# A change to a kernel

A Trainium2 kernel in raw Bass for eight cores. Each change is traced through the code before it is run; then its result is given, and at the end why.

## The inputs

From the reference program:

~~~python
D_MODEL = 4096
BATCH = 4
SEQ = 2048
DEPTH = 1
ATTN_WIDTH = D_MODEL // 2
CONV_WIDTH = D_MODEL - ATTN_WIDTH
MIX_WIDTH = ATTN_WIDTH + CONV_WIDTH
HEAD_DIM = 128
V_HEAD_DIM = 2 * HEAD_DIM
N_DIFF_HEADS = ATTN_WIDTH // V_HEAD_DIM
CONV_GROUP = 128
N_CONV_GROUPS = CONV_WIDTH // CONV_GROUP
CONV_TAPS = 31
ROPE_THETA = 500000.0
ROPE_DIM = HEAD_DIM // 4
D_FF = -(-8 * D_MODEL // (3 * 256)) * 256
Q_BLOCK = 128
Q_COLS = N_DIFF_HEADS * 2 * HEAD_DIM
K_COLS = N_DIFF_HEADS * 2 * HEAD_DIM
V_COLS = N_DIFF_HEADS * V_HEAD_DIM
GLU_COLS = 2 * CONV_WIDTH
N_IN = Q_COLS + K_COLS + V_COLS + GLU_COLS
DEEPNORM_ALPHA = (2 * DEPTH) ** 0.25
DEEPNORM_BETA = (8 * DEPTH) ** -0.25
LN_EPS = 1e-5
MAX_POS_OFFSET = 1024
kernel_name = 'hybrid_diffattn_conformer_deepnorm'
def setup_inputs(seed: int = 0) -> dict:
    key = jax.random.key(seed)
    ks = jax.random.split(key, 24)
    f32 = jnp.float32
    L, D, F = DEPTH, D_MODEL, D_FF
    def nrm(k, shape, scale):
        return jax.random.normal(k, shape, f32) * scale
    x = nrm(ks[0], (BATCH, SEQ, D), 1.0)
    offset = jax.random.randint(ks[1], (BATCH, 1), 0, MAX_POS_OFFSET, dtype=jnp.int32)
    positions = offset + jnp.arange(SEQ, dtype=jnp.int32)[None, :]
    w_in = nrm(ks[2], (L, D, N_IN), D ** -0.5)
    b_glu = nrm(ks[3], (L, GLU_COLS), 0.02)
    conv_w = nrm(ks[4], (L, CONV_TAPS, CONV_WIDTH), CONV_TAPS ** -0.5)
    conv_b = nrm(ks[5], (L, CONV_WIDTH), 0.02)
    conv_ln_g = 1.0 + nrm(ks[6], (L, CONV_WIDTH), 0.02)
    conv_ln_b = nrm(ks[7], (L, CONV_WIDTH), 0.02)
    lam_q1 = nrm(ks[8], (L, HEAD_DIM), 0.1)
    lam_k1 = nrm(ks[9], (L, HEAD_DIM), 0.1)
    lam_q2 = nrm(ks[10], (L, HEAD_DIM), 0.1)
    lam_k2 = nrm(ks[11], (L, HEAD_DIM), 0.1)
    subln_g = 1.0 + nrm(ks[12], (L, V_HEAD_DIM), 0.02)
    w_o = nrm(ks[13], (L, MIX_WIDTH, D), MIX_WIDTH ** -0.5 * DEEPNORM_BETA)
    ln1_g = 1.0 + nrm(ks[14], (L, D), 0.02)
    ln1_b = nrm(ks[15], (L, D), 0.02)
    w_gate = nrm(ks[16], (L, D, F), D ** -0.5)
    w_up = nrm(ks[17], (L, D, F), D ** -0.5)
    w_down = nrm(ks[18], (L, F, D), F ** -0.5 * DEEPNORM_BETA)
    ln2_g = 1.0 + nrm(ks[19], (L, D), 0.02)
    ln2_b = nrm(ks[20], (L, D), 0.02)
    return {'x': x, 'positions': positions, 'w_in': w_in, 'b_glu': b_glu,
            'conv_w': conv_w, 'conv_b': conv_b, 'conv_ln_g': conv_ln_g, 'conv_ln_b': conv_ln_b,
            'lam_q1': lam_q1, 'lam_k1': lam_k1, 'lam_q2': lam_q2, 'lam_k2': lam_k2,
            'subln_g': subln_g, 'w_o': w_o, 'ln1_g': ln1_g, 'ln1_b': ln1_b,
            'w_gate': w_gate, 'w_up': w_up, 'w_down': w_down, 'ln2_g': ln2_g, 'ln2_b': ln2_b}
~~~

## The kernel

This version passes the check below. Parts that the changes do not touch are left out, as marked.

~~~python
import itertools
import math
import numpy as np
import concourse.bass as bass
import concourse.mybir as mybir
from concourse.bass_utils import run_bass_kernel_spmd
F32 = mybir.dt.float32
BF16 = mybir.dt.bfloat16
I32 = mybir.dt.int32
AF = mybir.ActivationFunctionType
ALU = mybir.AluOpType
AX = mybir.AxisListType
D = 4096
S = 2048
B = 4
TA = 1088
TB = S - TA
# ... lines 18 to 24 stand in the diff
SM_SCALE = 128.0 ** -0.5
NEG = -1.0e30
W_Q = 0
W_K = 16
W_V = 32
W_A = 48
W_G = 64
W_O = 80
# ... lines 33 to 39 stand in the diff
C_CLNG = C_CONVB + 16
C_CLNB = C_CLNG + 16
C_LN1G = C_CLNB + 16
C_LN1B = C_LN1G + 32
C_LN2G = C_LN1B + 32
C_LN2B = C_LN2G + 32
C_INVF = C_LN2B + 32
# ... lines 47 to 52 left out
class Buf:
    __slots__ = ("name", "writer", "readers", "sem", "cnt", "tw", "tr", "we")
    def __init__(self, name):
        self.name = name
        self.writer = None
        self.readers = []
# ... lines 59 to 63 left out
class SemPool:
# ... lines 65 to 70 left out
    def get(self):
        if self.i == len(self.sems):
            self.sems.append(self.nc.alloc_semaphore(name=f"s{self.i}"))
        s = self.sems[self.i]
        self.i += 1
        return s
COMPUTE = ("pe", "act", "dve", "pool")
class Prog:
    def __init__(self, nc, pool):
# ... lines 80 to 83 left out
        self.esem = {e: pool.get() for e in COMPUTE}
        self.ecnt = {e: 0 for e in COMPUTE}
        self.waited = {e: {} for e in self.eng}
# ... lines 87 to 89 left out
        self.dq = {}
        self.nid = 0
    def buf(self, name, dma=False):
        b = Buf(f"{name}#{self.nid}")
        self.nid += 1
        if dma:
            b.sem = self.sempool.get()
            self.dmabufs.append(b)
        return b
    def _waits(self, eng, toks):
# ... lines 100 to 104 left out
        for t in toks:
            if t is None:
                continue
            key, sem, val, src = t
# ... lines 109 to 132 left out
    def ready(self, reads, writes, eng="pe"):
# ... lines 134 to 139 left out
    def _time(self, eng, reads, writes, cost):
        t0 = max(self.clock[eng], self.ready(reads, writes, eng))
        t1 = t0 + cost
# ... lines 143 to 149 left out
    def op(self, eng, fn, reads=(), writes=(), cost=0.2):
        toks = self._deps(reads, writes)
        waits = self._waits(eng, toks)
        self.ecnt[eng] += 1
        tok = ("e_" + eng, self.esem[eng], self.ecnt[eng], eng)
        self.q[eng].append((waits, [fn], (self.esem[eng], 1)))
        self._time(eng, reads, writes, cost)
        self._update(tok, reads, writes)
# ... lines 158 to 166 left out
    def dma(self, queue, fns, reads, writes, owner, nbytes=0, extra=()):
        toks = self._deps(reads, writes) + list(extra)
        waits = self._waits(queue, toks)
        owner.cnt += 16 * len(fns)
        tok = ("d_" + owner.name, owner.sem, owner.cnt, "dma")
        self.q[queue].append((waits, list(fns), (owner.sem, 16)))
        t0 = max(self.clock[queue], self.ready(reads, writes, queue))
        self.clock[queue] = t0 + 0.1 * len(fns)
        if queue == "pool":
# ... lines 176 to 183 stand in the diff
        for b in writes:
            b.tw = t1
            b.tr = 0.0
            b.we = "dma"
        self._update(tok, reads, writes)
    def barrier(self):
        toks = self.snapshot()
        for e in self.eng:
            self.pending[e] = list(toks)
    def fence(self, targets, toks=None):
        toks = self.snapshot() if toks is None else toks
        for e in targets:
            self.pending[e] = self.pending[e] + list(toks)
    def replay(self, name, e):
        for waits, fns, inc in self.q[name]:
            for sem, val in waits:
                e.wait_ge(sem, val)
            for fn in fns:
                ins = fn(e)
                ins.then_inc(inc[0], inc[1])
        for sem, val in self._waits(name, []):
            e.wait_ge(sem, val)
def mmc(n):
    return max(64.0, n / 2.4 + 2.5) * 1e-3
def dvc(n):
    return (150.0 + 1.042 * n) * 1e-3
def acc_(n):
    return (190.0 + 0.834 * n) * 1e-3
class Mem:
# ... lines 213 to 217 left out
    def at(self, name, shape, dt, off):
        n = int(np.prod(shape[1:])) * (2 if dt == BF16 else 4)
        assert off + n <= self.top, (self.tag, name, off, n, self.top)
        return self.nc.alloc_sbuf_tensor_at(self.tag + name, list(shape), dt, offset=off), (off + n + 31) // 32 * 32
    def new(self, name, shape, dt):
        t, self.cur = self.at(name, shape, dt, self.cur)
        return t
def build_variant(nc, P, env, kind):
    tag = "ab"[kind]
    T = TB if kind else TA
    XN = XB0 if kind else TA
    XO = TA - XB0 if kind else 0
    Q0 = TA if kind else 0
    KEYS = S if kind else TA
    G = T // 2
# ... lines 233 to 239 stand in the diff
    IDENT = M.new("ident", [128, 128], BF16)
    MASK = M.new("mask", [128, 128], BF16)
    ONESF = M.new("onesf", [128, 128], F32)
    ONESC = M.new("onesc", [128, 128], BF16)
    G8 = M.new("g8", [128, 256], F32)
    LAMC = M.new("lamc", [128, 2], F32)
    AG1 = M.new("ag1", [128, 32], F32)
    AB1 = M.new("ab1", [128, 32], F32)
    EPSC = M.new("epsc", [128, 1], F32)
    SETb = P.buf("setup")
    KR = [CSTb, SETb]
    SLOT0 = M.cur
    SL = [M.at(f"sl{i}", [128, 4096], BF16, SLOT0 + 8192 * i)[0] for i in range(8)]
    SLh = [[P.buf(f"sl{i}{h}", dma=True) for h in range(2)] for i in range(8)]
# ... lines 254 to 259 stand in the diff
    BKb = [P.buf(f"bk{i}") for i in range(8)]
    class Ring:
        def __init__(self, ids):
            self.ids = list(ids)
            self.i = 0
        def peek(self):
            return self.ids[self.i % len(self.ids)]
        def next(self):
            r = self.ids[self.i % len(self.ids)]
            self.i += 1
            return r
    ringsl = Ring(range(4))
    ringgl = Ring(range(4, 8))
    def slot_half(s, half, widx, src_half=None):
        sh = half if src_half is None else src_half
        P.dma("pool", [lambda e: e.dma_start(out=SL[s][:, half * 2048:(half + 1) * 2048],
                                             in_=wst[widx * 128:(widx + 1) * 128, sh * 2048:(sh + 1) * 2048])],
              reads=[], writes=[SLh[s][half]], owner=SLh[s][half], nbytes=128 * 8192)
    def load_slot(widx, ring=ringsl):
        s = ring.next()
        for half in range(2):
            slot_half(s, half, widx)
        return s
# ... lines 283 to 324 left out
    up = [SLh[i][h] for i in range(4) for h in range(2)]
    def sop(eng, fn, reads=(), writes=(), cost=1.2):
        P.op(eng, fn, reads=[CSTb, TMPb, SCRb] + list(reads), writes=[SCRb, SETb] + up + list(writes), cost=cost)
# ... lines 328 to 376 left out
    class Job:
# ... lines 378 to 383 left out
        def part(self, k0, k1):
# ... lines 385 to 390 left out
            def fn(e):
                for kc in range(k0, k1):
                    ins = e.matmul(bk[0:self.rows, 0:self.n], lhsT=self.lhs(kc), rhs=self.rhs(kc), start=(kc == 0), stop=(kc == 31))
                return ins
            rd = [XTg[g] for g in range(k0 // 4, (k1 + 3) // 4)]
# ... lines 396 to 411 left out
    def splits(n, c0=0):
# ... lines 413 to 439 left out
        co, si = CO[:, x0:x0 + n], SI[:, x0:x0 + n]
# ... lines 441 to 453 left out
    def qk(wbase, o, dram, dlist, chunks, CO, SI, cb, scale, ring, first=None, part=None):
# ... lines 455 to 480 left out
    def vpanel(h, tiles, ring, kmaj=False):
        slots = [load_slot(W_V + 2 * h + k) for k in range(2)]
# ... lines 483 to 529 left out
    def glu(g, slots=None, done=()):
        if slots is None:
            slots = (load_slot(W_A + g, ringgl), load_slot(W_G + g, ringgl))
        for ci, (c0, n) in enumerate(gchunks):
# ... lines 534 to 552 left out
        for _ in range(4):
# ... lines 554 to 557 left out
        for ci, (c0, n) in enumerate(gchunks):
# ... lines 559 to 563 left out
        if sum(2 for _ in js) >= 8:
            break
    for _ in kmajor([j for q in js for j in q[2:]]):
        pass
    for g, ci, jg, ja in js:
        c0, n = gchunks[ci]
        glu_evac(g, c0, n, ja.bank, jg.bank)
    for g in range(2):
        for _ in glu(g, gs[g], pre_done[g]):
# ... lines 573 to 594 left out
        for _ in ogen:
# ... lines 596 to 602 left out
        for _ in glu(g):
            pump()
    ringp1.ids = [0, 1, 5, 6, 7] if kind else [0, 1]
# ... lines 606 to 616 left out
    SQ = [None] * 2
# ... lines 618 to 631 left out
    gview = lambda ap: ap.rearrange("p (c w) -> p c w", c=NCH)
    glslots = [SLh[i][h] for i in range(4, 8) for h in range(2)]
    def conv_ln():
        SB = [[2, 3], [6, 7]] if NCH == 2 else [[2], [4]]
        QB = [4, 5] if NCH == 2 else [3]
# ... lines 637 to 644 left out
            def fn(e):
                for c in range(NCH):
                    e.matmul(BK[sb[c]][:, 0:CW], lhsT=ONESC[:, :], rhs=CV[:, g, c * CW:(c + 1) * CW], start=(g == 0), stop=(g == 15))
                for c in range(NCH):
                    ins = e.matmul(BK[QB[c]][:, 0:CW], lhsT=ONESC[:, :], rhs=SQ[x][:, c * CW:(c + 1) * CW], start=(g == 0), stop=(g == 15))
                return ins
# ... lines 651 to 704 left out
    QTH = [p2.new(f"qth{i}", [128, 2, T], BF16) for i in range(2)]
    KTH = [p2.new(f"kth{i}", [128, 2, KEYS], BF16) for i in range(2)]
    VH = [p2.new(f"vh{i}", [128, NKT, 256], BF16) for i in range(2)]
    MST = [p2.new(f"mst{i}", [128, 2, T], BF16) for i in range(2)]
    ON = [p2.new(f"on{i}", [128, 256], BF16) for i in range(2)]
# ... lines 710 to 712 left out
    PT = [p2.new(f"pt{i}", [128, 4, 128], BF16) for i in range(2)]
# ... lines 714 to 716 left out
    PR_ = [p3.new(f"pr{i}", [128, 512], BF16) for i in range(NP_)]
# ... lines 718 to 729 left out
    BT, BO = 6, 7
# ... lines 731 to 757 left out
    class Step:
# ... lines 759 to 780 left out
                    def fn(e, m=m):
                        ins = e.matmul(BK[bk + m][0:nq, 0:w], lhsT=QTH[x][:, m, self.q0:self.q0 + nq], rhs=KTH[x][:, m, c0:c0 + w],
                                       start=True, stop=not diag)
                        if diag:
                            dw = self.kend - self.dk0
                            off = self.qs - self.dk0
                            ins = e.matmul(BK[bk + m][0:nq, self.dk0 - c0:self.kend - c0], lhsT=IDENT[:, off:off + nq], rhs=MASK[:, 0:dw],
                                           start=False, stop=True)
                        return ins
# ... lines 790 to 846 left out
        def tr(self, ci):
# ... lines 848 to 852 left out
            def emit():
                def fn(e):
                    for j in range(nj):
                        kw = min(128, w - 128 * j)
                        ins = e.matmul(BK[BT][0:kw, j * 128:j * 128 + nq], lhsT=PR_[pr][0:nq, j * 128:j * 128 + kw], rhs=IDENT[0:nq, 0:nq],
                                       start=True, stop=True)
                    return ins
                P.op("pe", fn, reads=rd, writes=wr, cost=nj * 0.081)
            return rd, wr, emit
        def trout(self, ci):
            nq = self.nq
            c0, w = self.chunks[ci]
# ... lines 865 to 869 left out
            src = BK[BT][0:kw, 0:nj * 128].rearrange("p (j q) -> p j q", j=nj)[:, :, 0:nq]
            P.op("act", lambda e: e.activation(out=PT[pt][0:kw, 0:nj, 0:nq], in_=src, func=AF.Copy),
                 reads=[BKb[BT]], writes=[PTb[pt]], cost=acc_(nj * nq))
        def pv(self, ci):
            x, nq = self.x, self.nq
            c0, w = self.chunks[ci]
# ... lines 876 to 879 left out
            rd, wr = [PTb[pt], VHb[x]], [BKb[BO]]
            def emit():
                def fn(e):
                    for j in range(nj):
                        kw = min(128, w - 128 * j)
                        ins = e.matmul(BK[BO][0:nq, 0:256], lhsT=PT[pt][0:kw, j, 0:nq], rhs=VH[x][0:kw, c0 // 128 + j, :],
                                       start=(ci == 0 and j == 0), stop=(lastc and j == nj - 1))
                    return ins
# ... lines 888 to 908 left out
        def ot(self):
            nq, y = self.nq, self.y
            rd, wr = [ONb[y]] + KR, [BKb[BT]]
            def emit():
                def fn(e):
                    for c in range(2):
                        ins = e.matmul(BK[BT][:, c * 128:c * 128 + nq], lhsT=ON[y][0:nq, c * 128:(c + 1) * 128], rhs=IDENT[0:nq, 0:nq],
                                       start=True, stop=True)
                    return ins
                P.op("pe", fn, reads=rd, writes=wr, cost=0.162)
            return rd, wr, emit
        def otout(self):
            nq, y, z = self.nq, self.y, self.h % 2
            src = BK[BT][:, 0:256].rearrange("p (c q) -> p c q", c=2)[:, :, 0:nq]
# ... lines 923 to 930 left out
    def attention():
# ... lines 932 to 941 left out
        while slot < len(work) or comb or trq or pvq or norm or otq or facs:
# ... lines 943 to 994 left out
                if n == 1 and len(comb) <= 4:
                    break
            if fa:
                for f in fa[1][2]:
                    f()
                comb += [(fa[0], c) for c in range(len(fa[0].chunks))]
# ... lines 1001 to 1010 stand in the diff
    xres_src = xto.rearrange("(c p) t -> p c t", p=128)
    def mix_load(half, gi, over=()):
# ... lines 1013 to 1020 stand in the diff
        s = None
        for dc in range(32):
            if dc % 2 == 0:
                s = ringsl.next()
            hh = dc % 2
            slot_half(s, hh, W_O + dc, half)
            if first:
                x = dc % 2
                P.dma("sp", [lambda e, x=x, dc=dc: e.dma_start(out=XR[x][:, :], in_=xres_src[:, dc, XO + tsl.start:XO + tsl.stop])], reads=[], writes=[XRb[x]], owner=XRb[x],
                      nbytes=512 * G)
            banks = [units.next() for _ in range(NCH)] if first else None
            u = None if first else units.next()
# ... lines 1033 to 1044 stand in the diff
                    cs = slice(c * CW, (c + 1) * CW)
                    P.op("dve", lambda e, x=x, cs=cs, out=out, dc=dc: e.scalar_tensor_tensor(out=ACC[:, dc, cs], in0=XR[x][:, cs], scalar=ALPHA, in1=out,
                                                                                      op0=ALU.mult, op1=ALU.add),
                         reads=[XRb[x]] + ob, writes=[ACCb[dc]], cost=dvc(CW))
# ... lines 1049 to 1055 stand in the diff
            self.bufs = [BKb[b] for b in banks]
            self.ap = PS[:, 512 * banks[0]:512 * (banks[-1] + 1)].rearrange("p (c w) -> p c w", c=NCH)[:, :, 0:CW]
        def mm(self, c):
            return BK[self.banks[c]][:, 0:CW]
    class Units:
        def __init__(self, groups):
            self.u = [Unit(g) for g in groups]
            self.i = 0
            self.pin = set()
        def next(self):
            while True:
                k = self.i % len(self.u)
                self.i += 1
                if k not in self.pin:
                    return self.u[k]
    def wo_pre():
        mix_load(1, 0, RTb + STGb + VSTb + [COSPb if kind else COSb])
        yield from wo_half(0, 1, ringp1, XRESP, XRESPb, True)
# ... lines 1074 to 1089 left out
    def weave(gen):
        for ms in gen:
# ... lines 1092 to 1110 left out
            rd, wr, emit = ms
# ... lines 1112 to 1122 left out
    if kind:
        while fill_step():
            pass
        ringp1.ids = list(range(8))
        for _ in vpanel(7, own_v, ringp1, kmaj=True):
            pass
        first = [load_slot(W_K + i) for i in range(4)]
        for _ in load_x(xtp, 1024):
            pass
        for _ in qk(W_K, 0, kts, KD[0], prev_k, COSP, SINP, COSPb, 1.0, ringp1, first):
            pass
        done.add(("pk", 0))
        ringp1.ids = [0, 1]
        fl[0] = itertools.chain(prev_items(), wo_pre())
        nxt[0] = None
    att_fence[0] = P.snapshot()
    P.fence(("act", "dve"), att_fence[0])
# ... lines 1140 to 1311 stand in the diff
    dr = lambda n, s, dt, kind: nc.dram_tensor(n, s, dt, kind=kind).ap()
    env = dict(
        wst=dr("wst", [NSLOT * 128, 4096], F32, "ExternalInput"),
        xto=dr("xto", [D, TA], F32, "ExternalInput"),
        xtp=dr("xtp", [D, XB0], F32, "ExternalInput"),
        posb=dr("posb", [128, S], I32, "ExternalInput"),
        cst=dr("cst", [128, NCST], F32, "ExternalInput"),
        tmp=dr("tmp", [128, NTMP], F32, "ExternalInput"),
        kind=dr("kind", [1, 16], I32, "ExternalInput"),
        yt=dr("yt", [D, TA], F32, "ExternalOutput"),
        qts=dr("qts", [2, 1024, TA], BF16, "Internal"),
# ... lines 1323 to 1328 stand in the diff
    pool = SemPool(nc)
    progs = []
    for kind in range(2):
        pool.rewind()
        P = Prog(nc, pool)
        build_variant(nc, P, env, kind)
        progs.append(P)
    flag = env["kind"]
# ... lines 1337 to 1343 left out
    with nc.Block() as block:
        @block.tensor
        def _(e):
            run(e, "pe")
        @block.scalar
        def _(e):
            run(e, "act")
        @block.vector
        def _(e):
            run(e, "dve")
        @block.gpsimd
        def _(e):
            run(e, "pool")
        @block.sync
        def _(e):
            run(e, "sp")
    return nc
def build_wstream(w_in, w_o, w_gate, w_up, w_down):
    wst = np.empty((NSLOT, 128, 4096), dtype=np.float32)
    def put_x(base, W, col0):
        Pn = W[:, col0:col0 + 256].reshape(32, 128, 256)
        for kq in range(2):
            wst[base + kq] = Pn[kq * 16:(kq + 1) * 16].transpose(1, 0, 2).reshape(128, 4096)
    def put_s(idx, W, cols):
        wst[idx] = W[:, cols].reshape(32, 128, 128).transpose(1, 0, 2).reshape(128, 4096)
# ... lines 1369 to 1376 left out
    for h in range(8):
        put_x(W_V + 2 * h, w_in, 4096 + 256 * h)
    for g in range(16):
        put_s(W_A + g, w_in, slice(6144 + 128 * g, 6144 + 128 * (g + 1)))
        put_s(W_G + g, w_in, slice(8192 + 128 * g, 8192 + 128 * (g + 1)))
    for dc in range(32):
        put_s(W_O + dc, w_o, slice(128 * dc, 128 * (dc + 1)))
# ... lines 1384 to 1390 stand in the diff
def prep_inputs(inp):
    g = lambda n: np.asarray(inp[n][0])
    x = np.asarray(inp["x"], dtype=np.float32)
    pos = np.asarray(inp["positions"]).astype(np.int32)
    wst = build_wstream(g("w_in"), g("w_o"), g("w_gate"), g("w_up"), g("w_down"))
    cst = np.zeros((128, NCST), dtype=np.float32)
    cst[:, C_BGLU:C_BGLU + 32] = col32(g("b_glu"))
    cst[:, C_CONVW:C_CONVW + 496] = g("conv_w").reshape(31, 16, 128).transpose(2, 1, 0).reshape(128, 496)
    for c, n, w in ((C_CONVB, "conv_b", 16), (C_CLNG, "conv_ln_g", 16), (C_CLNB, "conv_ln_b", 16), (C_LN1G, "ln1_g", 32), (C_LN1B, "ln1_b", 32),
                    (C_LN2G, "ln2_g", 32), (C_LN2B, "ln2_b", 32)):
# ... lines 1401 to 1406 left out
    for k, nm in enumerate(("lam_q1", "lam_k1", "lam_q2", "lam_k2")):
# ... lines 1408 to 1433 left out
~~~

## The check

Each version is built for the chip and then run in the instruction-level simulator with its race detector on. The run must end, and the outputs must be finite and agree with the reference within bounds. A version can fail by a data race, a semaphore race, a deadlock, NaN or inf, wrong values, a read of memory that it has not written, or a refusal by the build. The simulator fills memory that was never written with NaN and refuses most reads of bytes that still belong to an earlier tile. The race detector takes semaphore waits and drains, with what follows from them, as order. Queue order serves between TensorE's matmuls and transposes, except in the row-tile case below; on another engine it does not order a compute instruction's write after an earlier compute instruction's read, whatever the distance. It also counts as data races, when nothing orders them, two engines on one PSUM bank and 32-partition quadrant, reads included; two matmuls from different row tiles of one tiling mode into one bank and quadrant; and two Pool instructions in which different Q7 cores both read or both write the same 16 partitions, the cores being counted from each operand's start partition. A wait on an engine's compute instruction covers its earlier compute instructions. Most reads of SBUF or PSUM bytes last written under another tensor's name are refused, padding included.

## Change 1, to the kernel above

~~~diff
--- before.py
+++ after.py
@@ -18,7 +18,10 @@
 XB0 = 1024
 DFF = 11008
 NFB = DFF // 128
-FBG = 4
+KS = 4
+KL = 14
+NS = (NFB - KL) // KS
+NP1 = 8
 ALPHA = 2.0 ** 0.25
 LAMBDA_INIT = 0.8 - 0.6 * math.exp(0.0)
 EPS = 1e-5
@@ -33,7 +36,8 @@
 W_GT = 112
 W_UP = 112 + NFB
 W_DW = 112 + 2 * NFB
-NSLOT = 112 + 3 * NFB
+W_DL = W_DW + 4 * NS
+NSLOT = W_DL + 16
 C_BGLU = 0
 C_CONVW = C_BGLU + 32
 C_CONVB = C_CONVW + 16 * 31
@@ -176,8 +180,8 @@
             d = max(self.dq.get(queue, 0.0), t0) + nbytes / 315e3
             t1 = d + 2.0
         else:
-            d = max(self.dq.get(queue, 0.0), t0) + nbytes / 150e3
-            t1 = d + 5.0
+            d = max(self.dq.get(queue, 0.0), t0) + nbytes / 200e3
+            t1 = d + 3.0
         self.dq[queue] = d
         for b in reads:
             b.tr = max(b.tr, t1)
@@ -233,7 +237,7 @@
     NCH = 1 if G <= 512 else 2
     CW = G // NCH
     wst, xto, xtp, posb, cst, tmp, yt = (env[k] for k in ("wst", "xto", "xtp", "posb", "cst", "tmp", "yt"))
-    kts, qts, vsd, cvd, mts, PS = (env[k] for k in ("kts", "qts", "vsd", "cvd", "mts", "PS"))
+    kts, qts, vsd, cvd, mts, hsd, rsd, PS = (env[k] for k in ("kts", "qts", "vsd", "cvd", "mts", "hsd", "rsd", "PS"))
     M = Mem(nc, tag, (nc.sbuf_base + 63) // 64 * 64, nc.sbuf_top)
     CST = M.new("cst", [128, NCST], F32)
     CSTb = P.buf("cst", dma=True)
@@ -254,6 +258,7 @@
     XOFF = SLOT0 + 8 * 8192
     XSZ = max(32 * XN * 2, 32 * G * 4)
     ROFF = XOFF + XSZ
+    assert XOFF + 32 * T * 4 <= nc.sbuf_top and 32 * T * 4 <= XSZ + 64 * G * 2 + 8192
     XT, xe = M.at("xt", [128, 32, XN], BF16, XOFF)
     XTg = [P.buf(f"xt{k}", dma=True) for k in range(8)]
     BK = [PS[:, 512 * i:512 * (i + 1)] for i in range(8)]
@@ -1001,10 +1006,10 @@
             if cur and ci == len(st.chunks) - 1:
                 facs = (st, st.factors())
             slot += 1
-    MH, f0 = M.at("mh", [128, 32, G], BF16, ROFF)
+    HB = [M.at(f"hb{i}", [128, 32, G], BF16, ROFF + 64 * G * i)[0] for i in range(2)]
     ACC, _ = M.at("acc", [128, 32, G], F32, XOFF)
-    MHb = [P.buf(f"mh{k}") for k in range(32)]
-    MHd = P.buf("mhd", dma=True)
+    HBb = [[P.buf(f"hb{i}{k}") for k in range(32)] for i in range(2)]
+    MHd = [P.buf("mhd", dma=True) for _ in range(2)]
     ACCb = [P.buf(f"acc{i}") for i in range(32)]
     XRESPb = [P.buf("xresp", dma=True) for _ in range(2)]
     mpos = lambda kc: (kc - 16) % 32
@@ -1013,8 +1018,8 @@
         tsl = slice(gi * G, (gi + 1) * G)
         k0 = 16 * half
         rd = MTC[gi] if half else MTA
-        P.dma("sp", [lambda e, q=q: e.dma_start(out=MH[:, mpos(k0 + 4 * q):mpos(k0 + 4 * q) + 4, :], in_=mts[k0 + 4 * q:k0 + 4 * q + 4, :, tsl].rearrange("c p t -> p c t"))
-                     for q in range(4)], reads=rd, writes=[MHb[mpos(k)] for k in range(k0, k0 + 16)] + list(over), owner=MHd, nbytes=16 * 256 * G)
+        P.dma("sp", [lambda e, q=q: e.dma_start(out=HB[gi][:, mpos(k0 + 4 * q):mpos(k0 + 4 * q) + 4, :], in_=mts[k0 + 4 * q:k0 + 4 * q + 4, :, tsl].rearrange("c p t -> p c t"))
+                     for q in range(4)], reads=rd, writes=[HBb[gi][mpos(k)] for k in range(k0, k0 + 16)] + list(over), owner=MHd[gi], nbytes=16 * 256 * G)
     def wo_half(gi, half, units, XR, XRb, first):
         tsl = slice(gi * G, (gi + 1) * G)
         k0 = 16 * half
@@ -1033,12 +1038,12 @@
             for c in range(NCH):
                 out, ob = (BK[banks[c]][:, 0:CW], [BKb[banks[c]]]) if first else (u.mm(c), u.bufs)
                 for k1 in range(0, 16, 4):
-                    rd = [SLh[s][hh]] + [MHb[mpos(k0 + k)] for k in range(k1, k1 + 4)]
+                    rd = [SLh[s][hh]] + [HBb[gi][mpos(k0 + k)] for k in range(k1, k1 + 4)]
                     yield rd, ob
                     def fn(e, out=out, s=s, hh=hh, k1=k1, c=c):
                         for k in range(k1, k1 + 4):
                             ins = e.matmul(out, lhsT=SL[s][:, hh * 2048 + k * 128:hh * 2048 + (k + 1) * 128],
-                                           rhs=MH[:, mpos(k0 + k), c * CW:(c + 1) * CW], start=(k == 0), stop=(k == 15))
+                                           rhs=HB[gi][:, mpos(k0 + k), c * CW:(c + 1) * CW], start=(k == 0), stop=(k == 15))
                         return ins
                     P.op("pe", fn, reads=rd, writes=ob, cost=4 * mmc(CW))
                 if first:
@@ -1049,7 +1054,7 @@
             if not first:
                 a = gview(ACC[:, dc, :])
                 P.op("dve", lambda e, a=a, u=u: e.tensor_tensor(out=a, in0=a, in1=u.ap, op=ALU.add), reads=[ACCb[dc]] + u.bufs, writes=[ACCb[dc]], cost=dvc(G))
-                ln_accum(dc)
+                ln_accum(dc, ACC[:, dc, :], ACCb[dc])
     class Unit:
         def __init__(self, banks):
             self.banks = banks
@@ -1140,172 +1145,249 @@
     weave(attention())
     while fill_step():
         pass
-    ringsl.ids = list(range(8))
+    ringsl.ids = list(range(5))
     snap3 = P.snapshot()
-    XRES = [None] * 2
-    SQC = [None] * 2
-    OST = [None] * 2
-    HID = [None] * 2
+    S0 = SLOT0 + 5 * 8192
+    GB = (G * 4 + 31) // 32 * 32
+    f0 = S0
+    XRES, AST, SQC = [None] * 2, [None] * 2, [None] * 2
     for i in range(2):
-        HID[i], f0 = M.at(f"hid{i}", [128, FBG, G], BF16, f0)
         XRES[i], f0 = M.at(f"xres{i}", [128, G], F32, f0)
-        SQC[i], f0 = M.at(f"sqc{i}", [128, G], F32, f0)
-        OST[i], f0 = M.at(f"ost{i}", [128, G], F32, f0)
+        AST[i], f0 = M.at(f"ast{i}", [128, G], F32, f0)
     SUMV, f0 = M.at("sumv", [128, G], F32, f0)
     SQV, f0 = M.at("sqv", [128, G], F32, f0)
     LTMP, f0 = M.at("ltmp", [128, G], F32, f0)
-    HIDb = [P.buf("hid") for _ in range(2)]
+    HRB = KS * T * 2
+    HR0 = SLOT0 + 4 * 8192
+    RS0 = HR0 + 2 * HRB
+    E0 = RS0 + 2 * T * 4
+    assert f0 <= E0
+    HID = [None] * 2
+    for i in range(2):
+        SQC[i], E0 = M.at(f"sqc{i}", [128, G], F32, E0)
+        HID[i], E0 = M.at(f"hid{i}", [128, G], BF16, E0)
+    assert E0 <= SLOT0 + 8 * 8192
     XRESb = [P.buf("xres", dma=True) for _ in range(2)]
+    ASTb = [P.buf("ast", dma=True) for _ in range(2)]
     SQCb = [P.buf("sqc") for _ in range(2)]
-    OSTb = [P.buf("ost", dma=True) for _ in range(2)]
+    HIDb = [P.buf("hid", dma=True) for _ in range(2)]
     SUMVb, SQVb, LSTb = P.buf("sumv"), P.buf("sqv"), P.buf("lst")
     P.fence(("act", "dve", "sp", "pool"), snap3)
     UN = Units([[i] for i in range(8)] if NCH == 1 else [[2 * i, 2 * i + 1] for i in range(4)])
     GV = lambda t: gview(t[:, :])
-    def ln_accum(dc):
+    ln = dict(SUMV=SUMV, SQV=SQV, LTMP=LTMP, SQC=SQC, SUMVb=SUMVb, SQVb=SQVb, LSTb=LSTb, SQCb=SQCb)
+    def ln_accum(dc, A, Ab):
         x = dc % 2
+        SU, SV, SC = ln["SUMV"], ln["SQV"], ln["SQC"]
+        SUb, SVb, SCb = ln["SUMVb"], ln["SQVb"], ln["SQCb"]
         if dc == 0:
-            P.op("dve", lambda e: e.tensor_copy(out=SUMV[:, :], in_=ACC[:, 0, :]), reads=[ACCb[0]], writes=[SUMVb], cost=dvc(G / 2))
-            P.op("act", lambda e: e.activation(out=SQV[:, :], in_=ACC[:, 0, :], func=AF.Square), reads=[ACCb[0]], writes=[SQVb], cost=acc_(G))
+            P.op("dve", lambda e: e.tensor_copy(out=SU[:, :], in_=A), reads=[Ab], writes=[SUb], cost=dvc(G / 2))
+            P.op("act", lambda e: e.activation(out=SV[:, :], in_=A, func=AF.Square), reads=[Ab], writes=[SVb], cost=acc_(G))
         else:
-            P.op("dve", lambda e: e.tensor_tensor(out=SUMV[:, :], in0=SUMV[:, :], in1=ACC[:, dc, :], op=ALU.add), reads=[ACCb[dc], SUMVb], writes=[SUMVb], cost=dvc(G))
-            P.op("act", lambda e: e.activation(out=SQC[x][:, :], in_=ACC[:, dc, :], func=AF.Square), reads=[ACCb[dc]], writes=[SQCb[x]], cost=acc_(G))
-            P.op("dve", lambda e: e.tensor_tensor(out=SQV[:, :], in0=SQV[:, :], in1=SQC[x][:, :], op=ALU.add), reads=[SQCb[x], SQVb], writes=[SQVb], cost=dvc(G))
-    def ln_finish(us, uq):
-        P.op("act", lambda e: e.activation(out=GV(LTMP), in_=us.ap, func=AF.Square), reads=us.bufs, writes=[LSTb], cost=acc_(G))
-        P.op("dve", lambda e: e.tensor_tensor(out=GV(LTMP), in0=uq.ap, in1=GV(LTMP), op=ALU.subtract), reads=uq.bufs + [LSTb], writes=[LSTb], cost=dvc(G))
-        P.op("act", lambda e: e.activation(out=LTMP[:, :], in_=LTMP[:, :], func=AF.Sqrt, bias=EPSC[:, 0:1], scale=1.0), reads=[LSTb] + KR, writes=[LSTb], cost=acc_(G) + 1.4)
-        P.op("dve", lambda e: e.reciprocal(out=uq.ap, in_=GV(LTMP)), reads=[LSTb], writes=uq.bufs, cost=6.5e-3 * G)
-    def ln_mm(u, src, rd, start, stop):
+            P.op("dve", lambda e: e.tensor_tensor(out=SU[:, :], in0=SU[:, :], in1=A, op=ALU.add), reads=[Ab, SUb], writes=[SUb], cost=dvc(G))
+            P.op("act", lambda e: e.activation(out=SC[x][:, :], in_=A, func=AF.Square), reads=[Ab], writes=[SCb[x]], cost=acc_(G))
+            P.op("dve", lambda e: e.tensor_tensor(out=SV[:, :], in0=SV[:, :], in1=SC[x][:, :], op=ALU.add), reads=[SCb[x], SVb], writes=[SVb], cost=dvc(G))
+    def ln_mm(u, src, rd):
         def fn(e):
             for c in range(NCH):
-                ins = e.matmul(u.mm(c), lhsT=ONESF[:, :], rhs=src(c), start=start, stop=stop)
+                ins = e.matmul(u.mm(c), lhsT=ONESF[:, :], rhs=src[:, c * CW:(c + 1) * CW], start=True, stop=True)
             return ins
         P.op("pe", fn, reads=rd + KR, writes=u.bufs, cost=4 * mmc(G))
-    def ln_stats_acc():
+    def ln_stats():
         us, uq = UN.next(), UN.next()
-        ln_mm(us, lambda c: SUMV[:, c * CW:(c + 1) * CW], [SUMVb], True, True)
-        ln_mm(uq, lambda c: SQV[:, c * CW:(c + 1) * CW], [SQVb], True, True)
-        ln_finish(us, uq)
+        LT, LTb = ln["LTMP"], ln["LSTb"]
+        ln_mm(us, ln["SUMV"], [ln["SUMVb"]])
+        ln_mm(uq, ln["SQV"], [ln["SQVb"]])
+        P.op("act", lambda e: e.activation(out=GV(LT), in_=us.ap, func=AF.Square), reads=us.bufs, writes=[LTb], cost=acc_(G))
+        P.op("dve", lambda e: e.tensor_tensor(out=GV(LT), in0=uq.ap, in1=GV(LT), op=ALU.subtract), reads=uq.bufs + [LTb], writes=[LTb], cost=dvc(G))
+        P.op("act", lambda e: e.activation(out=LT[:, :], in_=LT[:, :], func=AF.Sqrt, bias=EPSC[:, 0:1], scale=1.0), reads=[LTb] + KR, writes=[LTb], cost=acc_(G) + 1.4)
+        P.op("dve", lambda e: e.reciprocal(out=uq.ap, in_=GV(LT)), reads=[LTb], writes=uq.bufs, cost=6.5e-3 * G)
+        UN.pin = {UN.u.index(us), UN.u.index(uq)}
         return us, uq
-    def ln_stats_mm():
-        us, uq = UN.next(), UN.next()
-        for dc in range(32):
-            x = dc % 2
-            P.op("act", lambda e, dc=dc, x=x: e.activation(out=SQC[x][:, :], in_=ACC[:, dc, :], func=AF.Square), reads=[ACCb[dc]], writes=[SQCb[x]], cost=acc_(G))
-            ln_mm(us, lambda c, dc=dc: ACC[:, dc, c * CW:(c + 1) * CW], [ACCb[dc]], dc == 0, dc == 31)
-            ln_mm(uq, lambda c, x=x: SQC[x][:, c * CW:(c + 1) * CW], [SQCb[x]], dc == 0, dc == 31)
-        ln_finish(us, uq)
-        return us, uq
-    def ln_norm(dc, us, uq):
-        a = gview(ACC[:, dc, :])
-        P.op("dve", lambda e: e.tensor_tensor(out=a, in0=a, in1=us.ap, op=ALU.subtract), reads=[ACCb[dc]] + us.bufs, writes=[ACCb[dc]], cost=dvc(G))
-        P.op("dve", lambda e: e.tensor_tensor(out=a, in0=a, in1=uq.ap, op=ALU.mult), reads=[ACCb[dc]] + uq.bufs, writes=[ACCb[dc]], cost=dvc(G))
-    def c1_chunk(dc, gi):
-        s = load_slot(W_O + dc)
+    def ln_norm(A, Ab, us, uq):
+        a = gview(A)
+        P.op("dve", lambda e: e.tensor_tensor(out=a, in0=a, in1=us.ap, op=ALU.subtract), reads=[Ab] + us.bufs, writes=[Ab], cost=dvc(G))
+        P.op("dve", lambda e: e.tensor_tensor(out=a, in0=a, in1=uq.ap, op=ALU.mult), reads=[Ab] + uq.bufs, writes=[Ab], cost=dvc(G))
+    RSD = [[P.buf("rsd") for _ in range(32)] for _ in range(2)]
+    def ln1_chunk(dc, us, uq, gi):
+        x = dc % 2
+        A = ACC[:, dc, :]
+        ln_norm(A, ACCb[dc], us, uq)
+        P.op("act", lambda e: e.activation(out=HB[gi][:, dc, :], in_=A, func=AF.Identity, scale=CST[:, C_LN1G + dc:C_LN1G + dc + 1],
+                                           bias=CST[:, C_LN1B + dc:C_LN1B + dc + 1]), reads=[ACCb[dc]] + KR, writes=[HBb[gi][dc]], cost=acc_(G) + 0.2)
+        P.op("act", lambda e: e.activation(out=AST[x][:, :], in_=A, func=AF.Identity, scale=AG1[:, dc:dc + 1], bias=AB1[:, dc:dc + 1]),
+             reads=[ACCb[dc]] + KR, writes=[ASTb[x]], cost=acc_(G) + 0.2)
+        P.dma("act", [lambda e: e.dma_start(out=rsd[dc, :, gi * G:(gi + 1) * G], in_=AST[x][:, :])], reads=[ASTb[x]], writes=[RSD[gi][dc]], owner=ASTb[x], nbytes=512 * G)
+    def xres_load(dc, gi):
         x = dc % 2
         t0 = XO + gi * G
         P.dma("sp", [lambda e: e.dma_start(out=XRES[x][:, :], in_=xres_src[:, dc, t0:t0 + G])], reads=[], writes=[XRESb[x]], owner=XRESb[x], nbytes=512 * G)
+    def wo_chunk(dc, gi):
+        s = load_slot(W_O + dc)
+        x = dc % 2
+        if dc == 0:
+            xres_load(0, gi)
+        if dc < 31:
+            xres_load(dc + 1, gi)
         u = UN.next()
         def fn(e):
             for kc in range(32):
                 for c in range(NCH):
-                    ins = e.matmul(u.mm(c), lhsT=SL[s][:, kc * 128:(kc + 1) * 128], rhs=MH[:, mpos(kc), c * CW:(c + 1) * CW], start=(kc == 0), stop=(kc == 31))
+                    ins = e.matmul(u.mm(c), lhsT=SL[s][:, kc * 128:(kc + 1) * 128], rhs=HB[gi][:, mpos(kc), c * CW:(c + 1) * CW], start=(kc == 0), stop=(kc == 31))
             return ins
-        P.op("pe", fn, reads=MHb + SLh[s], writes=u.bufs, cost=32 * NCH * mmc(CW))
+        P.op("pe", fn, reads=HBb[gi] + SLh[s], writes=u.bufs, cost=32 * NCH * mmc(CW))
         P.op("dve", lambda e: e.scalar_tensor_tensor(out=gview(ACC[:, dc, :]), in0=GV(XRES[x]), scalar=ALPHA, in1=u.ap, op0=ALU.mult, op1=ALU.add),
              reads=[XRESb[x]] + u.bufs, writes=[ACCb[dc]], cost=dvc(G))
-        ln_accum(dc)
+        ln_accum(dc, ACC[:, dc, :], ACCb[dc])
+    HSD = [[P.buf("hsd") for _ in range(NFB)] for _ in range(2)]
+    hidi = [0]
+    def GU(fb, groups):
+        sg_, su = load_slot(W_GT + fb), load_slot(W_UP + fb)
+        for gi in groups:
+            ug, uu = UN.next(), UN.next()
+            x = hidi[0] % 2
+            hidi[0] += 1
+            for s, u in ((sg_, ug), (su, uu)):
+                for c in range(NCH):
+                    def fn(e, s=s, u=u, c=c, gi=gi):
+                        for kc in range(32):
+                            ins = e.matmul(u.mm(c), lhsT=SL[s][:, kc * 128:(kc + 1) * 128], rhs=HB[gi][:, kc, c * CW:(c + 1) * CW], start=(kc == 0), stop=(kc == 31))
+                        return ins
+                    P.op("pe", fn, reads=HBb[gi] + SLh[s], writes=u.bufs, cost=32 * mmc(CW))
+            P.op("act", lambda e, x=x, ug=ug: e.activation(out=GV(SQC[x]), in_=ug.ap, func=AF.Silu), reads=ug.bufs, writes=[SQCb[x]], cost=acc_(G))
+            P.op("dve", lambda e, x=x, uu=uu: e.tensor_tensor(out=GV(HID[x]), in0=GV(SQC[x]), in1=uu.ap, op=ALU.mult),
+                 reads=[SQCb[x]] + uu.bufs, writes=[HIDb[x]], cost=dvc(G))
+            P.dma("sp", [lambda e, x=x, gi=gi: e.dma_start(out=hsd[fb, :, gi * G:(gi + 1) * G], in_=HID[x][:, :])], reads=[HIDb[x]], writes=[HSD[gi][fb]], owner=HIDb[x],
+                  nbytes=256 * G)
+    mix_load(0, 0)
+    mix_load(1, 1)
+    mix_load(0, 1)
+    for _ in wo_half(0, 0, UN, XRES, XRESb, False):
+        pass
+    us, uq = ln_stats()
+    for dc in range(32):
+        ln1_chunk(dc, us, uq, 0)
+        wo_chunk(dc, 1)
+    UN.pin = set()
+    ringsl.ids = list(range(4))
+    GU(0, [0])
+    us, uq = ln_stats()
+    for k in range(NP1 - 1):
+        for dc in range(32 * k // (NP1 - 1), 32 * (k + 1) // (NP1 - 1)):
+            ln1_chunk(dc, us, uq, 1)
+        GU(k + 1, [0])
+    UN.pin = set()
+    for fb in range(NP1):
+        GU(fb, [1])
+    NB = 2 * NCH
+    YA, _ = M.at("ya", [128, 32, T], F32, XOFF)
+    YAb = [P.buf(f"ya{i}") for i in range(32)]
+    HR = [M.at(f"hr{i}", [128, KS, T], BF16, HR0 + HRB * i)[0] for i in range(2)]
+    HRb = [P.buf(f"hr{i}", dma=True) for i in range(2)]
+    YD = [P.buf(f"yd{q}", dma=True) for q in range(4)]
+    bview = lambda ap: ap.rearrange("p (c w) -> p c w", c=NB)
+    lnold = SLh[4] + XRESb + ASTb + [SUMVb, SQVb, LSTb]
+    wide = [list(range(i, i + NB)) for i in range(0, 8, NB)]
+    wi = [0]
+    def hid_load(sp):
+        P.dma("sp", [lambda e, fi=fi: e.dma_start(out=HR[sp % 2][:, fi, :], in_=hsd[KS * sp + fi, :, :][:, 0:T]) for fi in range(KS)],
+              reads=[HSD[gi][KS * sp + fi] for gi in range(2) for fi in range(KS)], writes=[HRb[sp % 2]] + (lnold if sp < 2 else []), owner=HRb[sp % 2],
+              nbytes=KS * 256 * T)
+    def res_load(q):
+        d0 = 8 * q
+        old = ACCb if q < 2 else HBb[0] + HBb[1]
+        P.dma("sp", [lambda e: e.dma_start(out=YA[:, d0:d0 + 8, :], in_=rsd[d0:d0 + 8, :, 0:T].rearrange("c p t -> p c t"))],
+              reads=[RSD[gi][dc] for gi in range(2) for dc in range(d0, d0 + 8)], writes=YAb[d0:d0 + 8] + old, owner=YD[q], nbytes=8 * 512 * T)
+    for fb in range(NP1, NFB):
+        GU(fb, [0, 1])
+        if fb == NP1 + 2:
+            res_load(0)
+            res_load(1)
+            hid_load(0)
+            hid_load(1)
+    res_load(2)
+    res_load(3)
+    order = [(sp, q) for h in range(2) for sp in range(2) for q in range(2 * h, 2 * h + 2)] + [(sp, q) for sp in range(2, NS) for q in range(4)]
+    for sp, q in order:
+        for _ in range(1):
+            s = load_slot(W_DW + 4 * sp + q)
+            for dcl in range(8):
+                dc = 8 * q + dcl
+                banks = wide[wi[0] % len(wide)]
+                wi[0] += 1
+                def fn(e, banks=banks, s=s, dcl=dcl, sp=sp):
+                    for c in range(NB):
+                        for fi in range(KS):
+                            ins = e.matmul(BK[banks[c]][:, 0:CW], lhsT=SL[s][:, (dcl * KS + fi) * 128:(dcl * KS + fi + 1) * 128],
+                                           rhs=HR[sp % 2][:, fi, c * CW:(c + 1) * CW], start=(fi == 0), stop=(fi == KS - 1))
+                    return ins
+                P.op("pe", fn, reads=[HRb[sp % 2], SLh[s][dcl // 4]], writes=[BKb[b] for b in banks], cost=KS * NB * mmc(CW))
+                src = PS[:, 512 * banks[0]:512 * (banks[-1] + 1)].rearrange("p (c w) -> p c w", c=NB)[:, :, 0:CW]
+                y = bview(YA[:, dc, :])
+                P.op("dve", lambda e, src=src, y=y: e.tensor_tensor(out=y, in0=y, in1=src, op=ALU.add),
+                     reads=[YAb[dc]] + [BKb[b] for b in banks], writes=[YAb[dc]], cost=dvc(T))
+        if q == 3 and sp + 2 < NS:
+            hid_load(sp + 2)
+    HF0 = [RS0, HR0]
+    HF = [M.at(f"hf{i}", [128, KL, G], BF16, HF0[i])[0] for i in range(2)]
+    assert HF0[0] + KL * G * 2 <= SLOT0 + 8 * 8192 and KL * G * 2 <= 2 * HRB
+    HFb = [P.buf(f"hf{i}", dma=True) for i in range(2)]
+    WP = [M.at(f"wp{i}", [128, KL * 128], BF16, SLOT0 + 4096 * i)[0] for i in range(4)]
+    WPb = [P.buf(f"wp{i}", dma=True) for i in range(4)]
+    e0 = SLOT0 + 2 * 8192
+    T2 = {}
+    for n in ("s", "v", "l", "c0", "c1", "o0", "o1"):
+        T2[n], e0 = M.at("t2" + n, [128, G], F32, e0)
+    assert e0 <= SLOT0 + 4 * 8192
+    OST = [T2["o0"], T2["o1"]] + [M.at(f"os{i}", [128, G], F32, HF0[0] + i * GB)[0] for i in range(6)]
+    assert 6 * GB <= KL * G * 2
+    OSTb = [P.buf("ost", dma=True) for _ in range(8)]
+    s23 = [SLh[i][h] for i in (2, 3) for h in range(2)]
+    ln.update(SUMV=T2["s"], SQV=T2["v"], LTMP=T2["l"], SQC=[T2["c0"], T2["c1"]], SUMVb=P.buf("s2"), SQVb=P.buf("v2"), LSTb=P.buf("l2"),
+              SQCb=[P.buf("c2") for _ in range(2)])
+    for gi in range(2):
+        k0 = KS * NS
+        P.dma("sp", [lambda e, gi=gi: e.dma_start(out=HF[gi][:, 0:KL // 2, :], in_=hsd[k0:k0 + KL // 2, :, gi * G:(gi + 1) * G].rearrange("f p t -> p f t")),
+                     lambda e, gi=gi: e.dma_start(out=HF[gi][:, KL // 2:KL, :], in_=hsd[k0 + KL // 2:k0 + KL, :, gi * G:(gi + 1) * G].rearrange("f p t -> p f t"))],
+              reads=[HSD[gi][fb] for fb in range(k0, NFB)], writes=[HFb[gi]] + (HRb if gi else SQCb + HIDb), owner=HFb[gi], nbytes=KL * 256 * G)
+    P.fence(("dve", "act"), [b.writer for b in s23] + [t for b in s23 for t in b.readers])
     ytv = yt.rearrange("(c p) t -> p c t", p=128)
+    def piece(n):
+        dc, x = n % 32, n % 4
+        P.dma("pool", [lambda e: e.dma_start(out=WP[x][:, :], in_=wst[(W_DL + dc // 2) * 128:(W_DL + dc // 2 + 1) * 128, (dc % 2) * KL * 128:(dc % 2 + 1) * KL * 128])],
+              reads=[], writes=[WPb[x]] + (SLh[0] + SLh[1] if n < 4 else []), owner=WPb[x], nbytes=128 * KL * 512)
     def ln2_chunk(dc, us, uq, gi):
-        x = dc % 2
-        ln_norm(dc, us, uq)
-        P.op("act", lambda e: e.activation(out=OST[x][:, :], in_=ACC[:, dc, :], func=AF.Identity,
-                                           scale=CST[:, C_LN2G + dc:C_LN2G + dc + 1], bias=CST[:, C_LN2B + dc:C_LN2B + dc + 1]),
-             reads=[ACCb[dc]] + KR, writes=[OSTb[x]], cost=acc_(G) + 0.2)
-        P.dma("act", [lambda e: e.dma_start(out=ytv[:, dc, gi * G:(gi + 1) * G], in_=OST[x][:, :])], reads=[OSTb[x]], writes=[], owner=OSTb[x], nbytes=512 * G)
-    def mm32(u, s, c):
-        def fn(e):
-            for kc in range(32):
-                ins = e.matmul(u.mm(c), lhsT=SL[s][:, kc * 128:(kc + 1) * 128], rhs=MH[:, kc, c * CW:(c + 1) * CW], start=(kc == 0), stop=(kc == 31))
+        x = 2 + dc % 6 if gi else dc % 2
+        A = YA[:, dc, gi * G:(gi + 1) * G]
+        ln_norm(A, YAb[dc], us, uq)
+        P.op("act", lambda e: e.activation(out=OST[x][:, :], in_=A, func=AF.Identity, scale=CST[:, C_LN2G + dc:C_LN2G + dc + 1],
+                                           bias=CST[:, C_LN2B + dc:C_LN2B + dc + 1]), reads=[YAb[dc]] + KR, writes=[OSTb[x]] + ([HFb[0]] if gi and dc < 6 else []), cost=acc_(G) + 0.2)
+        P.dma("sp", [lambda e: e.dma_start(out=ytv[:, dc, gi * G:(gi + 1) * G], in_=OST[x][:, :])], reads=[OSTb[x]], writes=[], owner=OSTb[x], nbytes=512 * G)
+    for n in range(4):
+        piece(n)
+    st2 = None
+    for n in range(64):
+        gi, dc, x = n // 32, n % 32, n % 4
+        u = UN.next()
+        def fn(e, u=u, gi=gi, x=x):
+            for c in range(NCH):
+                for fi in range(KL):
+                    ins = e.matmul(u.mm(c), lhsT=WP[x][:, fi * 128:(fi + 1) * 128], rhs=HF[gi][:, fi, c * CW:(c + 1) * CW], start=(fi == 0), stop=(fi == KL - 1))
             return ins
-        P.op("pe", fn, reads=MHb + SLh[s], writes=u.bufs, cost=32 * mmc(CW))
-    for gi in range(2):
-        if gi == 0:
-            mix_load(0, 0)
-            for _ in wo_half(0, 0, UN, XRES, XRESb, False):
-                pass
-        us, uq = ln_stats_acc()
-        for dc in range(32):
-            ln_norm(dc, us, uq)
-            P.op("act", lambda e, dc=dc: e.activation(out=MH[:, dc, :], in_=ACC[:, dc, :], func=AF.Identity,
-                                                      scale=CST[:, C_LN1G + dc:C_LN1G + dc + 1], bias=CST[:, C_LN1B + dc:C_LN1B + dc + 1]),
-                 reads=[ACCb[dc]] + KR, writes=[MHb[dc]], cost=acc_(G) + 0.2)
-            P.op("act", lambda e, dc=dc: e.activation(out=ACC[:, dc, :], in_=ACC[:, dc, :], func=AF.Identity,
-                                                      scale=AG1[:, dc:dc + 1], bias=AB1[:, dc:dc + 1]),
-                 reads=[ACCb[dc]] + KR, writes=[ACCb[dc]], cost=acc_(G) + 0.2)
-        sbs = [list(range(i, min(i + FBG, NFB))) for i in range(0, NFB, FBG)]
-        def hid_out(fb, fi, hx, ug, uu):
-            x = fb % 2
-            P.op("act", lambda e: e.activation(out=GV(SQC[x]), in_=ug.ap, func=AF.Silu), reads=ug.bufs, writes=[SQCb[x]], cost=acc_(G))
-            P.op("dve", lambda e: e.tensor_tensor(out=gview(HID[hx][:, fi, :]), in0=GV(SQC[x]), in1=uu.ap, op=ALU.mult),
-                 reads=[SQCb[x]] + uu.bufs, writes=[HIDb[hx]], cost=dvc(G))
-        def GU(si):
-            hx = si % 2
-            fbs = sbs[si]
-            fi0 = 0
-            if si == 0:
-                ss = [load_slot(w + fb) for fb in fbs[:2] for w in (W_GT, W_UP)]
-                uu = [UN.next() for _ in ss]
-                for kc in range(32):
-                    for s, u in zip(ss, uu):
-                        def fn(e, s=s, u=u, kc=kc):
-                            for c in range(NCH):
-                                ins = e.matmul(u.mm(c), lhsT=SL[s][:, kc * 128:(kc + 1) * 128], rhs=MH[:, kc, c * CW:(c + 1) * CW], start=(kc == 0), stop=(kc == 31))
-                            return ins
-                        P.op("pe", fn, reads=[MHb[kc], SLh[s][kc // 16]], writes=u.bufs, cost=NCH * mmc(CW))
-                for fi, fb in enumerate(fbs[:2]):
-                    hid_out(fb, fi, hx, uu[2 * fi], uu[2 * fi + 1])
-                fi0 = 2
-            for fi, fb in list(enumerate(fbs))[fi0:]:
-                sg_, su = load_slot(W_GT + fb), load_slot(W_UP + fb)
-                ug, uu = UN.next(), UN.next()
-                for s, u in ((sg_, ug), (su, uu)):
-                    for c in range(NCH):
-                        mm32(u, s, c)
-                hid_out(fb, fi, hx, ug, uu)
-        def DOWN(si):
-            hx = si % 2
-            fbs = sbs[si]
-            slots = [load_slot(W_DW + fb) for fb in fbs]
-            for dc in range(32):
-                u = UN.next()
-                def fn(e, u=u, dc=dc):
-                    for c in range(NCH):
-                        for fi in range(len(fbs)):
-                            ins = e.matmul(u.mm(c), lhsT=SL[slots[fi]][:, dc * 128:(dc + 1) * 128], rhs=HID[hx][:, fi, c * CW:(c + 1) * CW],
-                                           start=(fi == 0), stop=(fi == len(fbs) - 1))
-                    return ins
-                P.op("pe", fn, reads=[HIDb[hx]] + [b for s in slots for b in SLh[s]], writes=u.bufs, cost=len(fbs) * NCH * mmc(CW))
-                a = gview(ACC[:, dc, :])
-                P.op("dve", lambda e, a=a, u=u: e.tensor_tensor(out=a, in0=a, in1=u.ap, op=ALU.add), reads=[ACCb[dc]] + u.bufs, writes=[ACCb[dc]], cost=dvc(G))
-        for si in range(len(sbs) + 1):
-            if si < len(sbs):
-                GU(si)
-            if si >= 1:
-                DOWN(si - 1)
-        us, uq = ln_stats_mm()
-        if gi == 0:
-            mix_load(1, 1)
-            mix_load(0, 1)
-            UN.pin = {UN.u.index(us), UN.u.index(uq)}
-            for dc in range(32):
-                ln2_chunk(dc, us, uq, 0)
-                c1_chunk(dc, 1)
-            UN.pin = set()
-        else:
-            for dc in range(32):
-                ln2_chunk(dc, us, uq, 1)
+        P.op("pe", fn, reads=[HFb[gi], WPb[x]], writes=u.bufs, cost=KL * NCH * mmc(CW))
+        if n + 4 < 64:
+            piece(n + 4)
+        if n == 32:
+            st2 = ln_stats()
+        A = YA[:, dc, gi * G:(gi + 1) * G]
+        P.op("dve", lambda e, u=u, A=A: e.tensor_tensor(out=gview(A), in0=gview(A), in1=u.ap, op=ALU.add), reads=[YAb[dc]] + u.bufs, writes=[YAb[dc]], cost=dvc(G))
+        ln_accum(dc, A, YAb[dc])
+        if gi and n >= 33:
+            ln2_chunk(n - 33, st2[0], st2[1], 0)
+    ln2_chunk(31, st2[0], st2[1], 0)
+    us, uq = ln_stats()
+    for dc in range(32):
+        ln2_chunk(dc, us, uq, 1)
     P.barrier()
 def build_program():
     nc = bass.Bass("TRN2", target_bir_lowering=False)
@@ -1323,6 +1405,8 @@
         kts=dr("kts", [2, 1024, S], BF16, "Internal"),
         vsd=dr("vsd", [8, S, 256], BF16, "Internal"),
         cvd=dr("cvd", [16, 128, TA], BF16, "Internal"),
+        hsd=dr("hsd", [NFB, 128, TA], BF16, "Internal"),
+        rsd=dr("rsd", [32, 128, TA], F32, "Internal"),
         mts=dr("mts", [32, 128, TA], BF16, "Internal"),
         PS=nc.alloc_psum_tensor("ps", [128, 4096], F32),
     )
@@ -1384,7 +1468,12 @@
     for fb in range(NFB):
         put_s(W_GT + fb, w_gate, slice(128 * fb, 128 * (fb + 1)))
         put_s(W_UP + fb, w_up, slice(128 * fb, 128 * (fb + 1)))
-        wst[W_DW + fb] = w_down[fb * 128:(fb + 1) * 128, :]
+    for sp in range(NS):
+        part = w_down[sp * KS * 128:(sp + 1) * KS * 128, :].reshape(KS, 128, 4, 8, 128)
+        wst[W_DW + 4 * sp:W_DW + 4 * sp + 4] = part.transpose(2, 1, 3, 0, 4).reshape(4, 128, 4096)
+    part = w_down[NS * KS * 128:, :].reshape(KL, 128, 16, 2, 128)
+    wst[W_DL:W_DL + 16] = 0.0
+    wst[W_DL:W_DL + 16, :, 0:2 * KL * 128] = part.transpose(2, 1, 3, 0, 4).reshape(16, 128, 2 * KL * 128)
     return wst.reshape(NSLOT * 128, 4096)
 def col32(v):
     return np.ascontiguousarray(v.reshape(-1, 128).T)
~~~

### Trace

1. Diff by hunk.
- Constants: `KS=4`, `KL=14`, `NS=(86-14)/4=18`, `NP1=8`; `W_DL=W_DW+72`, `NSLOT=W_DL+16`.
- `Prog.dma`: two cost figures only.
- env: DRAM `hsd`, `rsd`; a new assert on `XOFF + 32*T*4`.
- `MH` becomes `HB[0..1]` at `ROFF + 64*G*i`; one `MHd` per group.
- `mix_load`, `wo_half`: index `HB[gi]`; `ln_accum` takes its operand.
- Tail: ring of 5 slots, then 4; LN scratch in slots 5 to 7; gate/up for all blocks spilled to `hsd`, LN1 residual to `rsd`; `YA`, `HR`, `HF`, `WP`, `T2`, `OST` overlay older space.
- Host: `w_down` repacked.

2. Space, variant a (T=1088, G=544, NCH=2, CW=272). XSZ = 69632, each `HB` 34816. `YA` is 32*1088*4 = 139264 = 69632+2*34816, so rows 0 to 15 cover exactly `ACC` and rows 16 to 31 exactly both `HB`. Variant b (T=960, G=480): `YA` 122880, rows 0 to 15 are 61440 = `ACC`; `HB` starts at 65536, so rows 16 to 31 touch a gap and `HB`. The choice `old = ACCb if q < 2 else HBb[0] + HBb[1]` fits both.

3. Does `YA` fit the top? Constants total: cst is 704 columns plus a few left out, about 2.8 KB; the rest is 256+256+512+256+1024+32+128+128+32 = 2624. The sum is near 5.5 KB + 65536 + 139264 ≈ 210.3 KB above the base. The Trainium skill's SBUF page gives about 208 KiB usable, 212992 bytes. Some 2.6 KB remain, less the base alignment. NCST and the exact base are not printed, so this is not proven to the byte.

4. Scratch, offsets from SLOT0, variant a. `XRES`, `AST`: 40960 to 49664; `SUMV`, `SQV`, `LTMP` to 56192. HRB=8704, RS0=32768+17408=50176, E0=58880, so `assert f0 <= E0` holds. `SQC`, `HID` end at 65408 ≤ 65536. Variant b: f0=54400, E0=55808, end 61568. `T2` is 7*2176=15232 ≤ 16384. `HF[0]` ends at 50176+15232=65408; `HF[1]` 15232 ≤ 17408. All asserts hold.

5. First writes into slots 5 to 7 and `HB[1]`: old attention or slot data there? `P.fence(("act", "dve", "sp", "pool"), snap3)` precedes every such write, and these queues are the only SBUF writers. Closed.

6. `mix_load(1,1)` and `mix_load(0,1)` share `MHd[1]`, 64 increments each. Could 64 be met by mixed increments? `wo_chunk` reads all of `HBb[1]`, so it needs 128 as well as 64; only the full count releases the matmul. Group 0's second load sits behind the fence, after the first was consumed.

7. `wo_half(0,0)` then `ln_stats`, pinning two units. Variant a has four units, so `wo_chunk` alternates the other two. `ln1_chunk(dc,..,0)` overwrites `HB[0]` row dc while `wo_chunk` reads `HB[1]`; `HBb[0][dc]` holds the earlier PE readers. `wo_chunk` overwrites `ACC[dc]` after the reads through `ACCb[dc]`. `xres_load(dc+1)` is emitted after the DVE op of dc-1 that read the same `XRES`.

8. `GU(0,[0])` runs on the ring of slots 0 to 3, then `ln_stats` takes the next two units; `GU(1..7,[0])` need two units each and two are unpinned. The cuts 32k/7 cover all 32 rows, so `HB[1]` is complete before `GU(fb,[1])`. After that fb 8 to 85 run both groups. Every `hsd` block gets both halves, columns 0 to T.

9. Residual: `AST[x]` is written by ACT, then stored from the act queue with `owner=ASTb[x]`; the next ACT write waits that store as a reader. `res_load` names the `RSD` rows of both groups, so it waits the store counts. Likewise `hid_load` names `HSD` for its four blocks; at fb=10 blocks 0 to 7 are stored for both groups.

10. `HR[0]`, `HR[1]` at 32768 to 50176 cover slot 4, `XRES`, `AST` and the head of `SUMV`. `lnold = SLh[4] + XRESb + ASTb + [SUMVb, SQVb, LSTb]` lists them all, and slot 4 left the ring earlier. Order list: (0,0),(0,1),(1,0),(1,1),(0,2),(0,3),(1,2),(1,3), then sp 2 to 17. `hid_load(2)` follows (0,3), the last use of `HR[0]` for sp 0; `hid_load(3)` follows (1,3). Middle trip sp=9: `hid_load(11)` into `HR[1]` waits its PE readers. Last: sp=15 loads 17.

11. Down tile: offset (dcl*4+fi)*128, half `dcl//4`. Host: axes (KS,128,4,8,128) transposed (2,1,3,0,4) give q, partition, dcl, fi, column: agreement. Banks: NB=4 in a, groups 0-3 and 4-7, 4*272=1088; NB=2 in b. One 272- or 480-column matmul stays in its bank, and groups close per bank.

12. `HF[0]` overlays SUMV..LTMP and `SQC`, `HID`. The load lists `SQCb + HIDb`; the first three were waited on the same sp queue by `hid_load(0)`, and waits on an issuing queue hold later ones too. `HF[1]` lists `HRb`.

13. `T2` overlays slots 2 and 3: a fence on dve and act carries writers and readers of `s23`, and all first writers of `T2` are DVE or ACT. `WP` overlays slots 0 and 1: the first four pieces list `SLh[0] + SLh[1]`. `piece(n+4)` follows the matmul of n and waits `WPb[x]`. Last-piece columns: (dc%2)*1792+fi*128 matches the host's (16,128,2,14,128).

14. At n=32, `u` is taken, then `ln_stats` takes the two next units: distinct of four. `SUMV` then holds group 0 entire, since the add of n=32 is emitted later. Final `ln_stats` avoids the pinned pair. `OST[2..7]` over `HF[0]`: dc 0 to 5 list `HFb[0]`, whose PE readers are n<32.

15. Late binding, since functions run at `replay`: `fn` in the loops binds `banks`, `s`, `sp`, `u`, `gi`, `x` as defaults; `piece`, `ln2_chunk`, `GU` use parameters; `k0` at that level is set to 72 both times. Nothing is rebound under a pending lambda in printed lines.

16. Legality: casts stay on the pool queue (`piece`, slots); `hsd` and `rsd` moves keep their dtype on sp/act. DVE takes one PSUM input. New semaphores come to 23 more; the printed owners stay under the 256 on the core, of which some are reserved.

17. Nothing found fails on the printed lines. The riskiest new access is `T2` over slots 2 and 3, with no buffer tracking of its own; the `P.fence(("dve", "act"), ...)` line closes it. The leftover doubt is the space margin and lines left out that might still use a removed name. The forecast is a pass.

Verdict before the run: it passes the check (chance of passing: 82 in 100).

### Result

The version passed the check. It also gave the right result on a Trainium2 chip.

## Why change 1 passed

A near version failed with a data race:

~~~text
RaceCondition: Single-core race (core 0)
WRITE(hsd) without proper synchronization with prior op WRITE(hsd) that updates s75 to 128, but this WRITE only waited on s75 >= 112. Both are SDMA packets (numbered per (queue, engine) ring, over the whole run, in the order their producers registered them): prior is packets on HWDGE queue of SP (qSPDynamicHW) engines 0,1,2,3,4,5,6,7,8,9,10,11,12,13,14,15 (#321 on engine 0); current is packets on HWDGE queue of SP (qSPDynamicHW) engines 0,1,2,3,4,5,6,7,8,9,10,11,12,13,14,15 (#322 on engine 0): same ring (engine 0), but no packet from #321 up to (not including) #322 carries DMB or WB, and a bit [cut]
[cut]
~~~

From that version to this one:

~~~diff
--- before.py
+++ after.py
@@ -22,5 +22,5 @@
 KL = 14
 NS = (NFB - KL) // KS
-NP1 = 7
+NP1 = 8
 ALPHA = 2.0 ** 0.25
 LAMBDA_INIT = 0.8 - 0.6 * math.exp(0.0)
@@ -1250,5 +1250,5 @@
             for s, u in ((sg_, ug), (su, uu)):
                 for c in range(NCH):
-                    def fn(e, s=s, u=u, c=c):
+                    def fn(e, s=s, u=u, c=c, gi=gi):
                         for kc in range(32):
                             ins = e.matmul(u.mm(c), lhsT=SL[s][:, kc * 128:(kc + 1) * 128], rhs=HB[gi][:, kc, c * CW:(c + 1) * CW], start=(kc == 0), stop=(kc == 31))
@@ -1258,5 +1258,5 @@
             P.op("dve", lambda e, x=x, uu=uu: e.tensor_tensor(out=GV(HID[x]), in0=GV(SQC[x]), in1=uu.ap, op=ALU.mult),
                  reads=[SQCb[x]] + uu.bufs, writes=[HIDb[x]], cost=dvc(G))
-            P.dma("sp", [lambda e, x=x: e.dma_start(out=hsd[fb, :, gi * G:(gi + 1) * G], in_=HID[x][:, :])], reads=[HIDb[x]], writes=[HSD[gi][fb]], owner=HIDb[x],
+            P.dma("sp", [lambda e, x=x, gi=gi: e.dma_start(out=hsd[fb, :, gi * G:(gi + 1) * G], in_=HID[x][:, :])], reads=[HIDb[x]], writes=[HSD[gi][fb]], owner=HIDb[x],
                   nbytes=256 * G)
     mix_load(0, 0)
~~~

The version holds because every deferred function that needs the group number keeps its own copy. `replay` calls `fn(e)` only after the whole program is built, when the loop variable of `for gi in groups:` has its last value. In `GU`, both `def fn(e, s=s, u=u, c=c, gi=gi):` and `lambda e, x=x, gi=gi:` fix it at definition.

The near version lacked both bindings. For `GU(fb, [0, 1])` both stores would go to `hsd[fb, :, G:2 * G]` and both groups would multiply by `HB[1]`. Calls with one group are unharmed.

Dependencies are recorded at once, with the right `gi`: `writes=[HSD[gi][fb]]` names two different buffers, so no wait joins the two stores. The message fits this exactly. Each store adds 16, so 112 is seven stores from one `HID` buffer and 128 is the eighth. The later write waited only for the seventh. With `NP1 = 7` there, 14 one-group stores come first, seven from each `HID` buffer, so the pair is the group 0 and group 1 stores of the first two-group call. The `NP1` line of the diff does not touch the bindings.

The deciding rule comes from the code, Python's late binding. The message adds that one SP ring does not order the writes, as the Trainium skill's DMA page also states. The reads of the unwritten first halves of those blocks are not run.

The trace in hindsight. Step 15 decided it: functions run at `replay`, and `gi` is among the names it finds bound as defaults. That closes the very fault of the near version, though it names neither of the two lines in `GU`.

One statement is false. Step 17 says `T2` has "no buffer tracking of its own". `ln.update` gives it `s2`, `v2`, `l2` and two `c2`, and `OSTb` covers `o0` and `o1`. Only the link to slots 2 and 3 is missing, and the fence supplies it.

Step 3 rested on an unprinted base and `NCST`. The build settles that space and shows that no removed name breaks it. Step 12 gives variant a's overlays only. In variant b `HF[0]` starts at 48128 and also covers the tail of `AST`, which ends at 48640; `lnold` covers it.

To carry over. When a change puts deferred instruction functions inside a new loop, check that each captured loop variable is a default or a parameter, because the dependency lists evaluated at once can name other bytes than the function later touches.
